# A change to a kernel

A Trainium2 kernel in raw Bass. Each change is traced through the code before it is run; then its result is given, and at the end why.

## The inputs

From the reference program:

~~~python
D_MODEL = 2048
BATCH = 1
SEQ = 256
DEPTH = 1
CTX_LEN = 256
GRID_W = 64
EPS = 1e-6
N_MOD = 6
CONV_DIM = 2048
CONV_WIDTH = 31
DN_HEADS = 16
DN_DK = 128
DN_DV = 128
DN_QK = DN_HEADS * DN_DK
DN_V = DN_HEADS * DN_DV
SHORT_CONV = 5
CHUNK = 64
PEER_HEADS = 8
PEER_KEYS = 128
PEER_EXPERTS = PEER_KEYS * PEER_KEYS
PEER_QDIM = 256
PEER_HALF = PEER_QDIM // 2
PEER_TOPK = 16
PEER_BLOCK = 128
COL_GLU = 2 * CONV_DIM
COL_QKV = 2 * DN_QK + DN_V
COL_Z = DN_V
COL_AB = 4 * DN_HEADS
COL_BR = 2 * D_MODEL
IN_COLS = COL_GLU + COL_QKV + COL_Z + COL_AB + COL_BR
BRANCH_WIDTH = 1024
N_BRANCH = 3
A_HEADS = 8
A_KEY = 128
A_VAL = BRANCH_WIDTH // A_HEADS
A_FDIM = A_HEADS * A_KEY
A_CHUNK = 64
B_HEADS = 8
B_HDIM = BRANCH_WIDTH // B_HEADS
B_CONV = 4
B_C = 8.0
C_HDIM = 64
C_HEADS = BRANCH_WIDTH // C_HDIM
C_GROUPS = 2
C_STATE = 128
C_CONV = 4
C_CHUNK = 128
C_CONV_DIM = BRANCH_WIDTH + 2 * C_GROUPS * C_STATE
IN_COLS_2 = sum(SPLITS)
_first_inputs = second_inputs
def setup_inputs(seed=0):
    out = dict(first_inputs(seed))
    for name, value in second_inputs(seed + 1).items():
        if name != "x":
            out[name + "_2"] = value
    return out
def setup_inputs(seed=0):
    import zlib
    import numpy as np
    out = dict(_drawn_inputs(seed))
    spreads = {}
    factors = {'conv_b': 3.73,
     'conv_ln_g': 2.973,
     'conv_ln_b': 5.666,
     'dn_norm_g': 3.004,
     'ssd_d_2': 28.961}
    for name, (base, spread) in spreads.items():
        noise = np.random.default_rng([zlib.crc32(name.encode()), seed]).standard_normal(out[name].shape)
        drawn = base * np.exp(spread * noise) if base else spread * noise
        out[name] = jnp.asarray(drawn.astype(out[name].dtype))
    for name, factor in factors.items():
        out[name] = (out[name] * factor).astype(out[name].dtype)
    return out
~~~

## The kernel

This version passes the check below. Parts that the changes do not touch are left out, as marked.

~~~python
import concourse.bass as bass
from concourse import mybir
from contextlib import ExitStack
P = 128
D = 2048
KT = D // P
L = 256
EPS = 1e-6
SLOTS = 4
HEADS = 16
SHORT = 5
WIDTH = 31
ROWW = 64
# ... lines 14 to 31 left out
def flat(ap):
    return ap.rearrange("p s c -> p (s c)")
class Core:
    def __init__(self, nc, ctx, inputs):
        self.nc, self.i = nc, inputs
        sb = lambda name, shape: ctx.enter_context(nc.sbuf_tensor(name, shape, F32))
        sem = lambda name: ctx.enter_context(nc.semaphore(name))
        at = -(-nc.sbuf_base // 32) * 32
        self.arena = sb("arena", [P, 200, L])
        self.rounded = [nc.alloc_sbuf_tensor_at(f"rounded{q}", [P, 4, L], F32R, offset=at + q * 4 * L * 4)
                        for q in range(50)]
        self.dt_raw = sb("dt_raw", [P, L])
        self.cols = sb("cols", [P, NCOLS])
        self.cst = sb("cst", [P, 2 * P])
        self.ident, self.ones = self.cst[:, 0:P], self.cst[:, P:2 * P]
        self.silu_c = sb("silu_c", [P, 32])
        self.mod_x, self.mod_c = sb("mod_x", [P, 96]), sb("mod_c", [P, 32])
        self.gain1, self.gain2 = sb("gain1", [P, 32]), sb("gain2", [P, 16])
        self.eps, self.neg_a = sb("eps", [P, 2]), sb("neg_a", [P, 1])
        self.gst = sb("gst", [P, 4, 2])[:]
        self.ps = [ctx.enter_context(nc.psum_tensor(f"bank{b}", [P, 512], F32)) for b in range(8)]
        self.iota = self.t(195, 1)[:, 0, 0:P]
# ... lines 54 to 58 left out
        self.tile_done, self.tile_out = sem("tile_done"), sem("tile_out")
        self.tokens_in, self.taps_in, self.eps_set = sem("tokens_in"), sem("taps_in"), sem("eps_set")
        self.raw_loaded = [sem(f"weights_in_raw{r}") for r in range(2)]
        self.hi_done, self.lo_done, self.half_done = sem("weights_hi"), sem("weights_lo"), sem("half_multiplied")
        self.saved = sem("x_saved")
        self.plain_loaded = [sem(f"plain_weights_in_raw{r}") for r in range(2)]
        self.inverse_out, self.rows_out, self.spilled = sem("inverse_blocks_out"), sem("decay_rows_out"), sem("spilled")
        self.keys_in = sem("peer_keys_in")
# ... lines 67 to 70 left out
    def sem(self, stage, name):
        if stage not in self.stage_sems:
            taken = self.stage_sems[stage] = []
            def finish():
                self.nc.clear_and_free_semaphores(taken)
                self.nc.all_engine_barrier()
            stage.callback(finish)
        self.stage_sems[stage].append(self.nc.alloc_semaphore(name))
        return self.stage_sems[stage][-1]
    def t(self, slot, n):
        return self.arena[:, slot:slot + n, :]
    def r(self, slot, n):
        return self.rounded[slot // 4][:, slot % 4:slot % 4 + n, :]
    def raw(self, r):
        return self.ring(r)
    def staged(self, part, b):
        return self.r(16 + 8 * b + 4 * part, 4).rearrange("p s c -> p (s c)")
# ... lines 88 to 104 left out
def linear(k, name, w, tiles, rhs, n, evac_on, evac, following=None, side=None, following3=None):
    nc = k.nc
    side = side or {}
    s0, e0 = k.seq, k.evacs
# ... lines 109 to 112 left out
        block = stage.enter_context(nc.Block())
# ... lines 114 to 153 left out
        def evacuate(eng):
            with eng.Fori(0, groups) as g:
                for r in range(SLOTS):
                    eng.wait_ge(k.tile_done, g * SLOTS + (s0 + r + 1))
                    evac(eng, g * SLOTS + r, k.ps[r][:, 0:n]).then_inc(k.tile_out, 1)
        if evac_on == "scalar":
            @block.scalar
            def _(act):
                evacuate(act)
                if "scalar" in side:
                    side["scalar"](act)
            if "vector" in side:
                @block.vector
                def _(dve):
                    side["vector"](dve)
        else:
            @block.vector
            def _(dve):
                evacuate(dve)
            if "scalar" in side:
                @block.scalar
                def _(act):
                    side["scalar"](act)
        if "gpsimd" in side:
            @block.gpsimd
            def _(pool):
                side["gpsimd"](pool)
    k.seq += tiles
    k.evacs += tiles
def split(k, name, src, hi, lo, slots=KT, saves=0):
    with ExitStack() as stage:
        high, low = k.sem(stage, f"{name}_high"), k.sem(stage, f"{name}_low")
        block = stage.enter_context(k.nc.Block())
        @block.scalar
        def _(act):
            if saves:
                act.wait_ge(k.saved, 16 * saves)
            for q in range(0, slots, 4):
                act.activation(k.r(hi + q, 4), k.t(src + q, 4), ACT.Copy).then_inc(high, 1)
        @block.vector
        def _(dve):
            for q in range(0, slots, 4):
                dve.wait_ge(high, q // 4 + 1)
                dve.tensor_tensor(k.r(lo + q, 4), k.t(src + q, 4), k.r(hi + q, 4), ALU.subtract).then_inc(low, 1)
# ... lines 198 to 227 left out
        sem = k.raw_loaded[r] if following is None else k.slot_loaded[r]
        sp.dma_start(k.ring(r), src[r]).then_inc(sem, 16)
def linear3(k, name, w, tiles, hi, lo, evac_on, evac, following3=None, side=None, pairs=False, following=None):
    nc = k.nc
    side = side or {}
    s, e0 = k.raws, k.evacs
# ... lines 234 to 236 left out
        block = stage.enter_context(nc.Block())
        @block.sync
        def _(sp):
            if "sync" in side:
                side["sync"](sp)
            load_raw(k, sp, w, tiles, s)
            load_next(k, sp, following, following3, s + tiles)
# ... lines 244 to 281 left out
        def _(act):
            def make(g, r, first):
                for q in range(2):
                    make_high(k, act, g, r, q, s, first)
            engine(act, make, evac_on == "scalar")
        @block.vector
        def _(dve):
            def make(g, r, first):
                for q in range(2):
                    make_low(k, dve, g, r, q, s)
            engine(dve, make, evac_on == "vector")
# ... lines 293 to 300 left out
        sem = lambda n: k.sem(stage, n)
# ... lines 302 to 305 left out
        block = stage.enter_context(nc.Block())
# ... lines 307 to 327 left out
        def _(pool):
            pool.memset(k.eps[:, 0:1], EPS).then_inc(k.eps_set, 1)
            pool.memset(k.eps[:, 1:2], P * EPS).then_inc(k.eps_set, 1)
        @block.scalar
        def _(act):
            act.wait_ge(k.eps_set, 2)
            act.wait_ge(cols_in, 32)
            act.activation(k.silu_c[:], k.cols[:, 0:32], ACT.Silu).then_inc(silu_done, 1)
            with act.Fori(0, NCH // 2) as pair:
                for a in range(2):
                    act.wait_ge(step, pair * 8 + 4 * (a + 1))
                    act.copy(rows_of(bass.ds(pair * 4 + 2 * a, 2)), k.ps[4 + a][0:2, 0:CH]).then_inc(kept, 1)
# ... lines 340 to 375 left out
def rms_norm(k, name, src, dst, tmp, n, parts, wait_tokens=False):
    nc = k.nc
    with ExitStack() as stage:
        sem = lambda s: k.sem(stage, f"{name}_{s}")
        squared, added, root, inverse, scaled, written = (sem(s) for s in (
            "squared", "added", "root", "inverse", "scaled", "written"))
        block = stage.enter_context(nc.Block())
# ... lines 383 to 399 left out
        def _(pe):
            for t in range(KT):
                pe.wait_ge(squared, t + 1)
                pe.matmul(k.ps[0][:, 0:n], k.ones[:], tmp(t % 2), start=(t == 0),
                          stop=(t == KT - 1)).then_inc(added, 1)
# ... lines 405 to 421 left out
    sums = [flat(k.t(176 + 2 * a, 2)) for a in range(2)]
# ... lines 423 to 496 left out
def channel_norm(k, name, tile, tiles, per_sum, n, scale, bias, tmp0, before=None, after=None, beside=None):
    nc = k.nc
    tmp = lambda r: k.t(tmp0 + 2 * r, 2).rearrange("p s c -> p (s c)")[:, 0:n]
    sums = 4 // per_sum
# ... lines 501 to 503 left out
        sem = lambda s: k.sem(stage, f"{name}_{s}")
        activated, squared, summed, root, inverse, scaled = (sem(s) for s in (
            "activated", "squared", "summed", "root", "inverse", "scaled"))
        block = stage.enter_context(nc.Block())
# ... lines 508 to 527 left out
        def _(pe):
            with pe.Fori(0, tiles // 4) as g:
                for r in range(4):
                    pe.wait_ge(squared, g * 4 + (r + 1))
                    mm = pe.matmul(bank(r)[:, 0:n], k.ones[:], tmp(r), start=(r % per_sum == 0),
                                   stop=(r % per_sum == per_sum - 1))
                    if r % per_sum == per_sum - 1:
                        mm.then_inc(summed, 1)
# ... lines 536 to 574 left out
def query_stage(k, w, hi, lo, w_next):
    nc = k.nc
    s, e0 = k.raws, k.evacs
    tiles = w.shape[0]
    halves = 2 * tiles
    x = lambda t: k.t(144 + t, 1)[:, 0, :]
    mean = k.t(196, 1)[:, 0, :]
    square = lambda t: k.t(197 + t % 2, 1)[:, 0, :]
    tmp = (192, 174)
    with ExitStack() as stage:
        sem = lambda n: k.sem(stage, f"query_{n}")
        summed, meaned, centred, squared, added, step, silued = (sem(n) for n in (
            "ln_summed", "ln_mean", "ln_centred", "ln_squared", "ln_added", "conv_step", "conv_kept"))
        block = stage.enter_context(nc.Block())
        @block.sync
        def _(sp):
            for j in range(2, tiles):
                sp.wait_ge(k.lo_done, 2 * (s + j - 2) + 2)
                sp.dma_start(k.raw(j % 2), w[j]).then_inc(k.raw_loaded[j % 2], 16)
            for r in range(2):
                sp.wait_ge(k.lo_done, 2 * (s + tiles - 2 + r) + 2)
                sp.dma_start(k.raw(r), w_next[r]).then_inc(k.plain_loaded[r], 16)
        @block.tensor
        def _(pe):
            for i in range(halves):
# ... lines 600 to 603 left out
                for m in range(8):
                    wh, wl = (k.staged(p, q)[:, m * P:(m + 1) * P] for p in range(2))
# ... lines 606 to 621 left out
        def _(act):
            def high(j, q):
                if q == 0:
                    act.wait_ge(k.raw_loaded[j % 2], 16 * ((s + j) // 2) + 16)
                act.wait_ge(k.half_done, 2 * (s + j) + q - 1)
                act.activation(k.staged(0, q), k.raw(j % 2)[:, q * 1024:(q + 1) * 1024], ACT.Copy).then_inc(k.hi_done, 1)
            def evacuate(j):
                act.wait_ge(k.half_done, 2 * (s + j + 1))
                act.copy(k.t(160 + j, 1)[:, 0, :], k.ps[j % 4][:, 0:L]).then_inc(k.tile_out, 1)
            def keep(n):
                p, b = n // 2, n % 2
                act.wait_ge(step, 10 * p + 9 + b)
                act.activation(k.t(80 + 2 * n, 2), k.t(tmp[n % 2], 2), ACT.Silu).then_inc(silued, 1)
# ... lines 635 to 658 left out
        def _(dve):
            def low(j, q):
                dve.wait_ge(k.hi_done, 2 * (s + j) + q + 1)
                dve.tensor_tensor(k.staged(1, q), k.raw(j % 2)[:, q * 1024:(q + 1) * 1024], k.staged(0, q),
                                  ALU.subtract).then_inc(k.lo_done, 1)
# ... lines 664 to 678 left out
def conv_stage(k, w, following3, scratch):
    nc = k.nc
    tiles = w.shape[0]
# ... lines 682 to 684 left out
    square = lambda n: k.t(184 + 2 * (n % 4), 2)
# ... lines 686 to 692 left out
    with ExitStack() as stage:
        sem = lambda n: k.sem(stage, f"conv_{n}")
# ... lines 695 to 698 left out
        sq_done, summed, root, inverse, norm_turned, norm_kept, norm_out, split_high, split_low = (sem(n) for n in (
# ... lines 700 to 703 left out
        block = stage.enter_context(nc.Block())
# ... lines 705 to 756 left out
        def _(pool):
            pool.memset(sign[0:32, :], 1.0).then_inc(sign_set, 1)
            pool.memset(sign[32:64, :], -1.0).then_inc(sign_set, 1)
        @block.tensor
        def _(pe):
            def sums(first, last):
# ... lines 763 to 822 left out
        def _(act):
            def evacuate(j):
                act.wait_ge(tile_ready, j + 1)
                act.copy(k.t(64 + j, 1)[:, 0, :], k.ps[j % 4][:, 0:L]).then_inc(tile_kept, 1)
            def keep(n):
                p, b = n // 2, n % 2
                slot, width, _w0, j = pairs[p][b]
                act.wait_ge(step, 10 * p + 9 + b)
                act.activation(k.t(slot + width * j, width), k.t(tmp[n % 4], width), ACT.Silu).then_inc(kept, 1)
# ... lines 832 to 842 left out
            for t in range(KT):
                act.wait_ge(ln_scaled, t + 1)
                act.activation(x(t), x(t), ACT.Silu, bias=k.col("ln_b")[:, t:t + 1],
                               scale=k.col("ln_g")[:, t:t + 1]).then_inc(ln_done, 1)
# ... lines 847 to 969 left out
def delta_prepare(k, w, hi, lo, slot_of, following3, scratch):
    nc = k.nc
    s, e0 = k.raws, k.evacs
    tiles = w.shape[0]
# ... lines 974 to 991 left out
    halves = 2 * tiles
    with ExitStack() as stage:
        sem = lambda n: k.sem(stage, f"prep_{n}")
# ... lines 995 to 1000 left out
        block = stage.enter_context(nc.Block())
# ... lines 1002 to 1051 left out
        def _(pe):
# ... lines 1053 to 1062 left out
            for i in range(halves):
# ... lines 1064 to 1067 left out
                for m in range(8):
                    wh, wl = (k.staged(p, q)[:, m * P:(m + 1) * P] for p in range(2))
# ... lines 1070 to 1078 left out
        def _(act):
            def high(j, q):
                if q == 0:
                    act.wait_ge(k.raw_loaded[j % 2], 16 * ((s + j) // 2) + 16)
                act.wait_ge(k.half_done, 2 * (s + j) + q - 1)
                act.activation(k.staged(0, q), k.raw(j % 2)[:, q * 1024:(q + 1) * 1024], ACT.Copy).then_inc(k.hi_done, 1)
            def evacuate(j):
                act.wait_ge(k.half_done, 2 * (s + j + 1))
                if j == 0:
                    act.wait_ge(k.spilled, 96)
                if j == 32:
                    for b in range(2):
                        act.wait_ge(m_out[b], 16 * HEADS // 2)
                        act.wait_ge(aq_out[b], 16 * HEADS // 2)
                act.copy(k.t(slot_of(j), 1)[:, 0, :], k.ps[j % 4][:, 0:L]).then_inc(k.tile_out, 1)
# ... lines 1094 to 1104 left out
            def differences(h, d):
# ... lines 1106 to 1108 left out
                for c in range(CHUNKS):
                    ins = act.activation(e[h % 2][:, d, c, :], grow[h % 2][:, d, c, :], ACT.Relu,
                                         bias=percol(k.gsum, h, c, d), scale=-1.0)
                if d == 1:
                    ins.then_inc(relu_done, 1)
            def decays(h, d):
                act.wait_ge(relu_done, h + 1)
                for c in range(CHUNKS):
                    ins = act.activation(e[h % 2][:, d, c, :], e[h % 2][:, d, c, :], ACT.Exp,
                                         bias=lnbeta(h, c, d), scale=-1.0)
# ... lines 1119 to 1154 left out
        def _(dve):
            def low(j, q):
                dve.wait_ge(k.hi_done, 2 * (s + j) + q + 1)
                dve.tensor_tensor(k.staged(1, q), k.raw(j % 2)[:, q * 1024:(q + 1) * 1024], k.staged(0, q),
                                  ALU.subtract).then_inc(k.lo_done, 1)
# ... lines 1160 to 1237 left out
def delta_scan(k, y_slot, gate_slot, z_slot, br_slot, scratch):
# ... lines 1239 to 1268 left out
    def corners(level, d, transposed):
        low = (d == 0) == transposed
# ... lines 1271 to 1273 left out
    with ExitStack() as stage:
        sem = lambda n: k.sem(stage, f"dn_{n}")
# ... lines 1276 to 1280 left out
        tr_ready, ksc_done, kneg_done, vtok_done, w_ready, o_ready, o_kept, gate_done, gated = (sem(n) for n in (
# ... lines 1282 to 1288 left out
        block = stage.enter_context(nc.Block())
        @block.sync
        def _(sp):
# ... lines 1292 to 1308 left out
            for h in range(HEADS):
# ... lines 1310 to 1332 left out
                if h == 0:
                    sp.dma_start(k.t(y_slot, 16), scratch["y"]).then_inc(y_in, 16)
# ... lines 1335 to 1466 left out
        def _(act):
            def keep(h, ready, kept, level, transposed, step, dst):
                act.wait_ge(ready[0], h + 1)
                corner(act, level, 0, transposed, h, step, dst).then_inc(kept[0], 1)
# ... lines 1471 to 1477 left out
            def gates(n):
                slot, func = ((gate_slot, ACT.Sigmoid), (z_slot, ACT.Silu), (br_slot, ACT.Sigmoid))[n // 4]
# ... lines 1480 to 1509 left out
        def _(pool):
            for x in (x5, x6):
                pool.memset(x.rearrange("p d c t -> p (d c t)"), 0.0).then_inc(zerox, 1)
        @block.vector
        def _(dve):
            def keep(h, ready, kept, level, transposed, step, dst):
                dve.wait_ge(ready[1], h + 1)
                corner(dve, level, 1, transposed, h, step, dst).then_inc(kept[1], 1)
            def scaled(h, dst, table, done):
# ... lines 1519 to 1531 left out
            def new_state(h, s):
                for d in range(2):
# ... lines 1534 to 1537 left out
                    else:
# ... lines 1539 to 1541 left out
                        dve.scalar_tensor_tensor(out=state[d], in0=state[d], scalar=percol(k.etot, h, c, d),
                                                 in1=bank(S[d])[:, 2, :], op0=ALU.mult, op1=ALU.add).then_inc(s_done[d], 1)
# ... lines 1544 to 1549 left out
            scaled(0, ksc[0], k.kdec, ksc_done)
            scaled(0, kneg, k.negegc, kneg_done)
# ... lines 1552 to 1558 left out
            for h in range(HEADS):
                n = h + 1
                w_kept_(h)
                if n < HEADS:
                    scaled(n, ksc[n % 2], k.kdec, ksc_done)
                new_state(h, 0)
                if n < HEADS:
                    keep(n, x5_ready, x5_kept, 5, True, X5, x5)
                    scaled(n, kneg, k.negegc, kneg_done)
# ... lines 1568 to 1571 left out
                    keep(n, z5_ready, z5_kept, 5, False, Z5, invt[n % 2])
                new_state(h, 2)
                if n < HEADS:
                    keep(n, x6_ready, x6_kept, 6, True, X6, x6)
                    keep(n, z6_ready, z6_kept, 6, False, Z6, invt[n % 2])
                outputs(h)
                if 5 <= h < 9:
                    q = h - 5
                    if q == 0:
                        dve.wait_ge(y_in, 16)
                    dve.wait_ge(gate_done, q + 1)
                    dve.tensor_tensor(k.t(y_slot + 4 * q, 4), k.t(y_slot + 4 * q, 4), k.t(gate_slot + 4 * q, 4),
                                      ALU.mult).then_inc(gated, 1)
def elementwise(k, name, ops):
    with ExitStack() as stage:
        finished = k.sem(stage, f"{name}_finished")
        block = stage.enter_context(k.nc.Block())
        @block.vector
# ... lines 1590 to 1595 stand in the diff
    nc = k.nc
    s, e0 = k.raws, k.evacs
    tiles = u.shape[0]
    UNITS = 2 * PEER_HEADS
    CHOOSE, TURN, PLACE = 56, 4, 64
    LAST = CHOOSE + TURN + PLACE
    row = lambda slot: k.t(slot, 1)[:, 0, :]
    keys = flat(k.t(key_slot, 8)).rearrange("p (f h n) -> p f h n", f=2, h=PEER_HEADS)
    scores = flat(k.t(score_slot, 16))
    i1, i2, wrow = row(197), row(198), row(199)
    i1t, i2t, wt = row(192), row(193), row(194)
    hot1, hot2 = (row(196 + m).rearrange("p (t n) -> p t n", n=P) for m in range(2))
    weights = k.t(w_slot, P)
    spare = w_slot + 32
    early, late = (lambda r: row(spare + r % 2)), (lambda r: row(198 + r % 2))
    work = [(193, 194, 196), (spare + 2, spare + 3, spare + 4)]
    with ExitStack() as stage:
        sem = lambda n: k.sem(stage, f"peer_{n}")
# ... lines 1614 to 1616 left out
        block = stage.enter_context(nc.Block())
        @block.sync
        def _(sp):
            def load(t0, g, r):
                sp.wait_ge(k.lo_done, g * (2 * SLOTS) + (2 * (s + t0 + r - 2) + 2))
                src = u[t0 + r] if isinstance(g, int) else u[bass.ds(g * SLOTS + (t0 + r), 1)].rearrange("a p n -> (a p) n")
                sp.dma_start(k.raw(r % 2), src).then_inc(k.raw_loaded[r % 2], 16)
            def spill(t0, g, r, buffer):
                sp.wait_ge(k.tile_out, g * SLOTS + (e0 + t0 + r + 1))
                dst = acts_dram[t0 + r] if isinstance(g, int) else acts_dram[
                    bass.ds(g * SLOTS + (t0 + r), 1)].rearrange("a p n -> (a p) n")
# ... lines 1628 to 1642 left out
            for r in range(2):
                sp.wait_ge(k.lo_done, 2 * (s + tiles - 2 + r) + 2)
                sp.dma_start(k.raw(r), v[r]).then_inc(k.raw_loaded[r], 16)
# ... lines 1646 to 1648 left out
            for r in range(SLOTS):
                sp.wait_ge(k.act_out[r % 2], 32)
                sp.dma_start(row(192 + r), acts_dram[r]).then_inc(k.act_in[r], 16)
        @block.tensor
        def _(pe):
            def score(first):
                pe.wait_ge(k.keys_in, 32)
                for b in range(first, first + 4):
                    if first:
                        pe.wait_ge(copied, b - 3)
                    tt, hp = b // 4, b % 4
# ... lines 1660 to 1665 left out
            def half(t0, g, r, q, first):
                if q == 0 and not first:
                    pe.wait_ge(k.tile_out, g * SLOTS + (e0 + t0 + r - 3))
                pe.wait_ge(k.lo_done, g * (2 * SLOTS) + (2 * (s + t0 + r) + q + 1))
                out = k.ps[r][:, 0:L]
                for m in range(8):
                    wh, wl = (k.staged(p, q)[:, m * P:(m + 1) * P] for p in range(2))
# ... lines 1673 to 1676 left out
                mm.then_inc(k.half_done, 1)
# ... lines 1678 to 1716 left out
        def _(act):
            def high(t0, g, r, q):
                if q == 0:
                    act.wait_ge(k.raw_loaded[r % 2], g * 32 + (16 * ((s + t0 + r) // 2) + 16))
                act.wait_ge(k.half_done, g * (2 * SLOTS) + (2 * (s + t0 + r) + q - 1))
                act.activation(k.staged(0, q), k.raw(r % 2)[:, q * 1024:(q + 1) * 1024], ACT.Copy).then_inc(k.hi_done, 1)
            def evacuate(t0, g, r, buffer, first=False):
                act.wait_ge(k.half_done, g * (2 * SLOTS) + 2 * (s + t0 + r + 1))
                if not first:
                    act.wait_ge(k.act_out[r % 2], g * 32 + 16 * ((t0 + r) // 2))
                act.activation(buffer(r), k.ps[r % 4][:, 0:L], ACT.Gelu_apprx_tanh).then_inc(k.tile_out, 1)
# ... lines 1728 to 1731 left out
            def keep(g, r):
                act.wait_ge(hots_read, g * (2 * SLOTS) + (2 * r + 2))
                at = bass.ds(g * SLOTS * 4 + 4 * r, 4)
                act.copy(weights[:, :, at].rearrange("p n t -> p t n"),
                         k.ps[4 + r % 2][:].rearrange("p (t n) -> p t n", n=P)).then_inc(kept, 1)
# ... lines 1737 to 1763 left out
            for r in range(SLOTS):
# ... lines 1765 to 1767 left out
                if r == 0:
                    act.wait_ge(tail, 1)
                    act.activation(wrow, row(194), ACT.Exp).then_inc(exp_done, 1)
# ... lines 1771 to 1784 left out
        def _(dve):
            def low(t0, g, r, q):
                dve.wait_ge(k.hi_done, g * (2 * SLOTS) + (2 * (s + t0 + r) + q + 1))
                dve.tensor_tensor(k.staged(1, q), k.raw(r % 2)[:, q * 1024:(q + 1) * 1024], k.staged(0, q),
                                  ALU.subtract).then_inc(k.lo_done, 1)
# ... lines 1790 to 1908 left out
def expert_output(k, v, act_slot, acts_dram, x_slot, gate, x_saved, following3):
    nc = k.nc
    s = k.raws
    tiles = v.shape[0]
    groups = tiles // SLOTS
    weights = k.t(act_slot, tiles)
    acts = lambda r: k.t(192 + r % SLOTS, 1)[:, 0, :]
    part = lambda m, r: k.r(196 + 2 * m + r % 2, 1)[:, 0, :]
    with ExitStack() as stage:
        added, weighted, a_high, a_low, x_in, kept, kept2, turned = (k.sem(stage, f"expert_{n}") for n in (
            "added", "acts_weighted", "acts_high", "acts_low", "x_in", "tokens0_kept", "tokens1_kept", "turned"))
        ytok = lambda tt: flat(k.t(act_slot + 8 * tt, 8))
        block = stage.enter_context(nc.Block())
# ... lines 1922 to 2018 left out
def save(k, slot, dram):
    with ExitStack() as stage:
        block = stage.enter_context(k.nc.Block())
        @block.sync
        def _(sp):
            sp.dma_start(dram, k.t(slot, KT)).then_inc(k.saved, 16)
def dt_product(k, h_slot):
    H = 16
    with ExitStack() as stage:
        w_in, dt_ready, kept = (k.sem(stage, f"dt_{n}") for n in ("weights_in", "ready", "kept"))
        block = stage.enter_context(k.nc.Block())
        wdt = flat(k.t(80, 1))
        @block.sync
        def _(sp):
            sp.dma_start(wdt, k.i["w_dt"]).then_inc(w_in, 16)
        @block.tensor
        def _(pe):
            pe.wait_ge(w_in, 16)
            for kt in range(KT):
                mm = pe.matmul(k.ps[0][0:H, 0:L], wdt[:, kt * H:(kt + 1) * H], k.t(h_slot + kt, 1)[:, 0, :],
                               start=(kt == 0), stop=(kt == KT - 1))
            mm.then_inc(dt_ready, 1)
        @block.scalar
        def _(act):
            act.wait_ge(dt_ready, 1)
            act.copy(k.dt_raw[0:H, :], k.ps[0][0:H, 0:L]).then_inc(kept, 1)
F_AT, BX_AT, Q_AT, I_AT, XBC_AT, ZA_AT, BZ_AT, CZ_AT = 64, 72, 80, 88, 96, 108, 116, 124
# ... lines 2046 to 2049 left out
def mixers(k, w, hi, lo, following3):
    nc = k.nc
    s, e0 = k.raws, k.evacs
    tiles = w.shape[0]
    halves = 2 * tiles
    H, G, SH, W = 8, 2, 16, 4
    wide = lambda slot, c: flat(k.t(slot + 4 * c, 4))
    tile = lambda slot, j: k.t(slot + j, 1)[:, 0, :]
    fs, t1s, keys, sums = F_AT, 148, 132, 140
    one = tile(172, 0)
# ... lines 2060 to 2091 left out
    with ExitStack() as stage:
        sem = lambda n: k.sem(stage, f"mix_{n}")
# ... lines 2094 to 2097 left out
        rgw_in, lam_a, lam_v, rg_conv, gated, sig, rg_a, rg_x, rg_r, rg_th, rg_root, rg_u, rg_h, rg_out = (sem(n) for n in (
            "rg_weights_in", "lam_act", "lam_dve", "rg_conv", "rg_gates_ready", "rg_sigmoids", "rg_act", "rg_x", "rg_r",
            "rg_th", "rg_root", "rg_u", "rg_h", "rg_out"))
        masks_in, turned, vtok_done, diff_done, e_done, qk_done, scored, masked, summed, off_ready, off_done, o_ready, o_done = (
            sem(n) for n in ("masks_in", "turned", "vtok_done", "diff_done", "e_done", "qk_done", "scored", "masked",
                             "summed", "off_ready", "off_done", "o_ready", "o_done"))
        z_silu, x_silu, ssd_conv, xs_turned, xdt_done, cb_ready, cb_done, row_ready, row_diff, row_exp, lm_done, y_ready, y_done = (
# ... lines 2105 to 2110 left out
        block = stage.enter_context(nc.Block())
# ... lines 2112 to 2129 left out
        def _(pool):
            pool.memset(one, 1.0).then_inc(ones_set, 1)
            for i in range(28):
                pool.wait_ge(masked, 4 + i + 1)
                if i >= 4:
                    pool.wait_ge(summed, i - 3)
                pool.tensor_tensor(diag[:, i % 4, :], diag[:, i % 4, :], tmp[i % 2], ALU.add).then_inc(summed, 1)
        @block.tensor
        def _(pe):
# ... lines 2139 to 2163 left out
            def v_turn():
                have(pe, 31)
                pe.wait_ge(sig, 16)
                for b in range(4):
                    for m in range(4):
                        tt, h = (4 * b + m) // H, (4 * b + m) % H
# ... lines 2170 to 2205 left out
            def x_turn():
                pe.wait_ge(x_silu, 2)
                pe.wait_ge(o_done, 8)
                for b in range(4):
                    tt, g = b // 2, b % 2
# ... lines 2211 to 2257 left out
            for i in range(halves):
# ... lines 2259 to 2263 left out
                for m in range(8):
                    wh, wl = (k.staged(p, half)[:, m * P:(m + 1) * P] for p in range(2))
# ... lines 2266 to 2305 left out
        def _(act):
            def high(j, half):
                if half == 0:
                    act.wait_ge(k.raw_loaded[j % 2], 16 * ((s + j) // 2) + 16)
                act.wait_ge(k.half_done, 2 * (s + j) + half - 1)
                act.activation(k.staged(0, half), k.raw(j % 2)[:, half * 1024:(half + 1) * 1024], ACT.Copy).then_inc(k.hi_done, 1)
            def evacuate(j):
                act.wait_ge(k.half_done, 2 * (s + j + 1))
                func = ACT.Sigmoid if j >= BEFORE_GATES + PLAIN_GATES else ACT.Copy
                act.activation(place(j), k.ps[j % 4][:, 0:L], func).then_inc(k.tile_out, 1)
# ... lines 2316 to 2342 left out
            def sigmoids(p, b):
# ... lines 2344 to 2347 left out
                for m, (dst, bias) in enumerate(((rs, "ba"), (igs, "bx"))):
                    act.activation(tile(dst, h), k.ps[4 + 2 * (p % 2) + b][:, m * L:(m + 1) * L], ACT.Sigmoid,
                                   bias=k.col(bias)[:, h:h + 1]).then_inc(sig, 1)
# ... lines 2351 to 2469 left out
        def _(dve):
            def low(j, half):
                dve.wait_ge(k.hi_done, 2 * (s + j) + half + 1)
                dve.tensor_tensor(k.staged(1, half), k.raw(j % 2)[:, half * 1024:(half + 1) * 1024], k.staged(0, half),
                                  ALU.subtract).then_inc(k.lo_done, 1)
# ... lines 2475 to 2498 left out
            def decay(c, step):
# ... lines 2500 to 2503 left out
                elif step == 1:
                    dve.wait_ge(dec_v, 2 * c + 1)
                    dve.tensor_tensor(ky, t1, f, ALU.subtract).then_inc(dec_v, 1)
            def scans(c, m):
                dve.wait_ge(ones_set, 1)
                for h in range(4 * c + 2 * m, 4 * c + 2 * m + 2):
                    dve.tensor_tensor_scan(tile(sums, h), one, tile(t1s, h), 0.0, ALU.mult, ALU.add).then_inc(scanned, 1)
            def lam_small():
# ... lines 2512 to 2514 left out
                dve.tensor_tensor(s1, s1, s2, ALU.add).then_inc(lam_v, 1)
# ... lines 2516 to 2518 left out
            def dt_small():
                dve.wait_ge(dt_a, 4)
                dve.scalar_tensor_tensor(out=dt, in0=dt, scalar=0.0, in1=dtmp, op0=ALU.max, op1=ALU.add).then_inc(dt_v, 1)
# ... lines 2522 to 2527 left out
            def rg_plus(c):
                dve.wait_ge(rg_a, 4 * c + 4)
                dve.wait_ge(rg_x, c + 1)
                dve.tensor_scalar(wide(xr, c), wide(ths, c), 1.0, None, ALU.add).then_inc(rg_r, 1)
            def rg_inverse(h):
                dve.wait_ge(rg_r, 2)
                dve.reciprocal(tile(xr, h), tile(xr, h)).then_inc(rg_r, 1)
# ... lines 2535 to 2540 left out
            def rg_scan(first):
                dve.wait_ge(rg_a, 16)
                for h in range(first, first + 2):
                    dve.wait_ge(rg_u, h // 4 + 1)
                    dve.tensor_tensor_scan(tile(ths, h), tile(as_, h), tile(igs, h), 0.0, ALU.mult, ALU.add).then_inc(rg_h, 1)
            halved = lambda ap, w_: ap.rearrange("p (n b w) -> p n b w", b=2, w=w_)
            def level(l, c, step):
# ... lines 2548 to 2550 left out
                if step == 0:
# ... lines 2552 to 2555 left out
                    dve.tensor_tensor(right(es), right(sums), mid, ALU.subtract).then_inc(diff_done, 1)
# ... lines 2557 to 2562 left out
            def mask(n, c):
                for b in (2 * c, 2 * c + 1):
# ... lines 2565 to 2569 left out
                    if i >= 2:
                        dve.wait_ge(summed, i - 1)
# ... lines 2572 to 2574 left out
            def xdts(first):
                for b in range(first, first + 2):
                    tt, g = b // 2, b % 2
# ... lines 2578 to 2587 left out
            def row_diffs(h):
                dve.wait_ge(row_ready, h + 1)
# ... lines 2590 to 2592 left out
                dve.tensor_scalar(lm[h % 2][:, L:384], k.ps[4 + h % 2][:, P:L], ccol[:, 1, h:h + 1], 0.0,
                                  ALU.subtract, ALU.min).then_inc(row_diff, 1)
# ... lines 2595 to 2597 left out
            def y_kept(h):
                at = slice(64 * (h % 2), 64 * (h % 2) + 64)
                dve.wait_ge(y_ready, h + 1)
                dve.scalar_tensor_tensor(out=oc(h // 2)[at, :], in0=xs(h // 2)[at, :], scalar=k.col("ssd_d")[at, h // 2:h // 2 + 1],
                                         in1=k.ps[6 + h % 2][at, 0:L], op0=ALU.mult, op1=ALU.add).then_inc(y_done, 1)
# ... lines 2603 to 2610 left out
            def h_inverse(h):
                dve.wait_ge(hroot, h // 2 + 1)
                at = hrs(h // 2)[:, L * (h % 2):L * (h % 2) + L]
                dve.reciprocal(at, at).then_inc(hinverse, 1)
# ... lines 2615 to 2622 left out
            def c_inverse(g):
                dve.wait_ge(croot, g + 1)
                dve.reciprocal(crs(g), crs(g)).then_inc(cinverse, 1)
# ... lines 2626 to 2629 left out
            def low_part(b, c, need):
                dve.wait_ge(split_high, need)
                x = k.t(OUT_LO[b] + 4 * c, 4)
                dve.tensor_tensor(k.r(OUT_LO[b] + 4 * c, 4), x, k.r(OUT_HI[b] + 4 * c, 4), ALU.subtract).then_inc(split_low, 1)
            rg, sc = rg_conv_(), ssd_conv_()
            for i in range(halves):
                low(i // 2, i % 2)
                if i == 9:
                    dve.tensor_scalar(dt, k.dt_raw[0:SH, :], k.col("ssd_dtb")[0:SH, :], None, ALU.add).then_inc(dt_v, 1)
# ... lines 2639 to 2716 left out
def program(nc, inputs, out):
    with ExitStack() as ctx:
        k = Core(nc, ctx, inputs)
        i = inputs
        def one(slot, count):
            return lambda j: k.t(slot, count)[:, bass.ds(j, 1), :].rearrange("p s c -> p (s c)")
        def fixed(slot):
            return lambda kt: k.t(slot + kt, 1)[:, 0, :]
        def rounded(slot):
            return lambda kt: k.r(slot + kt, 1)[:, 0, :]
        x1_saved = nc.dram_tensor("x1_saved", (P, KT, L), F32).ap()
# ... lines 2728 to 2732 left out
        def keep(slot, count, func=ACT.Copy):
            def evac(act, j, ps):
                return act.activation(one(slot, count)(j), ps, func)
            return evac
        w_in = i["w_in"]
        prologue(k, w_in)
        rms_norm(k, "norm1", lambda t: k.x_ctx(slice(0, 2 * L))[:, t, :],
                 lambda t, a: k.t(32 + t + (16 if a else 0), 1)[:, 0, :],
                 lambda b: k.t(96 + 2 * b, 2).rearrange("p s c -> p (s c)"), 2 * L,
                 [(0, L, k.gain1[:, 0:16], k.mod_x[:, 0:16]), (L, 2 * L, k.gain1[:, 16:32], k.mod_c[:, 0:16])],
# ... lines 2743 to 2745 left out
            sp.dma_start(k.t(194, 1)[:, 0, 0:48 * SHORT], i["taps5"]).then_inc(k.taps_in, 16)
        split(k, "split_h", 32, 160, 176)
        linear3(k, "gate", w_in[0:16], 16, rounded(160), rounded(176), "scalar", keep(64, 16, ACT.Sigmoid),
                w_in[16:18], side={"sync": load_taps})
        linear3(k, "glu", w_in[16:32], 16, rounded(160), rounded(176), "vector",
                lambda dve, j, ps: dve.tensor_tensor(one(64, 16)(j), ps, one(64, 16)(j), ALU.mult),
                following=w_in[32:36])
        linear(k, "kv", w_in[32:64], 32, k.hx, 2 * L, "scalar",
               lambda act, j, ps: act.copy(k.t(80, 64)[:, bass.ds(j * 2, 2), :].rearrange("p s c -> p (s c)"), ps),
               side=grid_conv_side(k), following3=w_in[64:66])
        split(k, "split_q", 32, 64, 176)
        query_stage(k, w_in[64:80], rounded(64), rounded(176), i["w_conv_out"])
        conv_stage(k, i["w_conv_out"], w_in[80:82], scratch)
        delta_prepare(k, w_in[80:128], rounded(48), rounded(32), lambda j: 112 + j if j < 32 else 32 + j, i["w_dn_out"],
                      scratch)
        delta_scan(k, 144, 112, 128, 64, scratch)
        o, z, br = one(160, 16), one(128, 16), one(64, 16)
# ... lines 2763 to 2792 stand in the diff
        rms_norm(k, "final1", fixed(32), lambda t, a: fixed(32)(t), lambda b: k.t(80 + b, 1)[:, 0, :], L,
                 [(0, L, k.col("final_g"), None)])
        rms_norm(k, "norm_2", fixed(32), lambda t, a: fixed(48)(t), lambda b: k.t(80 + b, 1)[:, 0, :], L,
                 [(0, L, k.col("norm_w"), None)])
        save(k, 32, x2_saved)
        dt_product(k, 48)
        split(k, "split_h3", 48, 32, 48, saves=2)
        wo2 = i["w_out_2"]
        mixers(k, w2, rounded(32), rounded(48), wo2[0:2])
        def load_x2(sp):
            sp.dma_start(k.t(32, 16), x2_saved).then_inc(k.tokens_in, 16)
        for b in range(3):
            gate = lambda j, b=b: flat(k.t(GATE_AT[b], 16)[:, bass.ds(j * 2, 2), :])
            linear3(k, f"out{b}", wo2[8 * b:8 * b + 8], 8, rounded(OUT_HI[b]), rounded(OUT_LO[b]), "vector",
                    lambda dve, j, ps, gate=gate: dve.tensor_tensor(gate(j), ps, gate(j), ALU.mult),
                    wo2[8 * b + 8:8 * b + 10] if b < 2 else None, pairs=True,
                    side={"sync": load_x2} if b == 0 else None)
        with ExitStack() as stage:
# ... lines 2811 to 2817 stand in the diff
        rms_norm(k, "final2", fixed(32), lambda t, a: fixed(32)(t), lambda b: k.t(64 + b, 1)[:, 0, :], L,
                 [(0, L, k.col("final_w"), None)])
        with ExitStack() as stage:
            stored = k.sem(stage, "stored")
            block = stage.enter_context(nc.Block())
            @block.sync
            def _(sp):
                sp.dma_start(out, k.t(32, 16)).then_inc(stored, 16)
                sp.wait_ge(stored, 16)
def _weights(w, kt=KT):
    import numpy as np
    w = np.asarray(w)
    n = w.shape[1] // P
    return np.ascontiguousarray(w.reshape(kt, P, n, P).transpose(2, 1, 0, 3)).reshape(n, P, kt * P)
def _channels(x):
    import numpy as np
    x = np.asarray(x)
    return np.ascontiguousarray(x.T.reshape(-1, P, x.shape[0]).transpose(1, 0, 2))
# ... lines 2836 to 2847 left out
def layouts(v):
# ... lines 2849 to 2852 left out
    z, ab, br = w_in[:, 10240:12288], w_in[:, 12288:12352], w_in[:, 12352:16448]
# ... lines 2854 to 2910 left out
~~~

## The check

Each version is built for the chip and then run in the instruction-level simulator with its race detector on. The run must end, and the outputs must be finite and agree with the reference within bounds. A version can fail by a data race, a semaphore race, a deadlock, NaN or inf, wrong values, a read of memory that it has not written, or a refusal by the build. The simulator fills memory that was never written with NaN and refuses most reads of bytes that still belong to an earlier tile. The race detector takes semaphore waits and drains, with what follows from them, as order. Queue order serves between TensorE's matmuls and transposes, except in the row-tile case below; on another engine it does not order a compute instruction's write after an earlier compute instruction's read, whatever the distance. It also counts as data races, when nothing orders them, two engines on one PSUM bank and 32-partition quadrant, reads included; two matmuls from different row tiles of one tiling mode into one bank and quadrant; and two Pool instructions in which different Q7 cores both read or both write the same 16 partitions, the cores being counted from each operand's start partition. A wait on an engine's compute instruction covers its earlier compute instructions. Most reads of SBUF or PSUM bytes last written under another tensor's name are refused, padding included.

## Change 1, to the kernel above

~~~diff
--- before.py
+++ after.py
@@ -1590,6 +1590,160 @@
         def _(dve):
             for op in ops:
                 op(dve).then_inc(finished, 1)
+def output_stage(k, weights, o_hi, o_lo, br_slot, y_slot, x_slot, following3, x_saved):
+    nc = k.nc
+    s, e0 = k.raws, k.evacs
+    tiles = 48
+    halves = 2 * tiles
+    w = lambda j: weights[j // 16][j % 16]
+    tile = lambda slot, j: k.t(slot + j, 1)[:, 0, :]
+    M_HI, M_LO, X1, T_HI, T_LO, SQ, Q = 80, 64, 96, 32, 48, 112, 64
+    inverse = k.gst[:, 0, :]
+    with ExitStack() as stage:
+        sem = lambda n: k.sem(stage, f"outs_{n}")
+        x_in, gated, merged, m_high, m_low, x_done, squared, spread, summed, root, inverted, row_ready, scaled, t_high, t_low = (
+            sem(n) for n in ("x_in", "gated", "merged", "m_high", "m_low", "x_done", "squared", "prescaled", "summed", "root",
+                             "inverted", "row_ready", "scaled", "t_high", "t_low"))
+        block = stage.enter_context(nc.Block())
+        @block.sync
+        def _(sp):
+            sp.dma_start(k.t(x_slot, 16), k.i["x"]).then_inc(x_in, 16)
+            for j in range(2, tiles):
+                sp.wait_ge(k.lo_done, 2 * (s + j - 2) + 2)
+                sp.dma_start(k.raw(j % 2), w(j)).then_inc(k.raw_loaded[j % 2], 16)
+                if j == 35:
+                    sp.wait_ge(x_done, KT)
+                    sp.dma_start(x_saved, k.t(X1, 16)).then_inc(k.saved, 16)
+                    sp.wait_ge(k.half_done, 2 * (s + 32))
+                    sp.dma_start(flat(k.t(80, 8)), k.i["peer_keys"]).then_inc(k.keys_in, 16)
+                    sp.dma_start(k.iota, k.i["cst"][:, 256 + 16 * P:256 + 17 * P]).then_inc(k.keys_in, 16)
+            load_next(k, sp, None, following3, s + tiles)
+            sp.wait_ge(k.saved, 16)
+        @block.tensor
+        def _(pe):
+            def sums(m):
+                pe.wait_ge(squared, m + 1)
+                for tt in range(2):
+                    mm = pe.matmul(k.ps[4 + tt][:, 0:1], tile(SQ, m % 4)[:, tt * P:(tt + 1) * P], k.ones[:, 0:1],
+                                   start=(m == 0), stop=(m == KT - 1))
+                mm.then_inc(summed, 1)
+            def spread_row():
+                pe.wait_ge(inverted, 1)
+                for tt in range(2):
+                    mm = pe.matmul(k.ps[6][:, tt * P:(tt + 1) * P], inverse[:, tt:tt + 1].broadcast_to([P, P]), k.ident[:],
+                                   start=True, stop=True)
+                mm.then_inc(row_ready, 1)
+            for i in range(halves):
+                j, q = i // 2, i % 2
+                if i == 64:
+                    sums(14)
+                    sums(15)
+                    spread_row()
+                if q == 0 and j >= 4:
+                    pe.wait_ge(k.tile_out, e0 + j - 3)
+                pe.wait_ge(k.lo_done, 2 * (s + j) + q + 1)
+                hi, lo = ((lambda kt: k.r(o_hi + kt, 1)[:, 0, :]), (lambda kt: k.r(o_lo + kt, 1)[:, 0, :])) if j < 16 else (
+                    (lambda kt: k.r(M_HI + kt, 1)[:, 0, :]), (lambda kt: k.r(M_LO + kt, 1)[:, 0, :])) if j < 32 else (
+                    (lambda kt: k.r(T_HI + kt, 1)[:, 0, :]), (lambda kt: k.r(T_LO + kt, 1)[:, 0, :]))
+                out = k.ps[j % 4][:, 0:L]
+                for m in range(8):
+                    wh, wl = (k.staged(p, q)[:, m * P:(m + 1) * P] for p in range(2))
+                    kt = 8 * q + m
+                    if j == 16:
+                        pe.wait_ge(m_low, kt + 1)
+                    if j == 32:
+                        pe.wait_ge(t_low, kt + 1)
+                    pe.matmul(out, wh, hi(kt), start=(kt == 0), stop=False)
+                    pe.matmul(out, wh, lo(kt), start=False, stop=False)
+                    mm = pe.matmul(out, wl, hi(kt), start=False, stop=(kt == KT - 1))
+                mm.then_inc(k.half_done, 1)
+                if 37 <= i < 64 and i % 2:
+                    sums((i - 37) // 2)
+        @block.scalar
+        def _(act):
+            def high(j, q):
+                if q == 0:
+                    act.wait_ge(k.raw_loaded[j % 2], 16 * ((s + j) // 2) + 16)
+                act.wait_ge(k.half_done, 2 * (s + j) + q - 1)
+                act.activation(k.staged(0, q), k.raw(j % 2)[:, q * 1024:(q + 1) * 1024], ACT.Copy).then_inc(k.hi_done, 1)
+            def merged_high(m):
+                act.wait_ge(merged, m + 1)
+                act.activation(k.r(M_HI + m, 1), k.t(M_LO + m, 1), ACT.Copy).then_inc(m_high, 1)
+            def square(m):
+                act.wait_ge(x_done, m + 1)
+                if m >= 4:
+                    act.wait_ge(summed, m - 3)
+                act.activation(tile(SQ, m % 4), tile(X1, m), ACT.Square).then_inc(squared, 1)
+            def prescale(m):
+                act.activation(tile(T_LO, m), tile(X1, m), ACT.Identity, scale=k.gain2[:, m:m + 1]).then_inc(spread, 1)
+            def evacuate(m):
+                act.wait_ge(k.half_done, 2 * (s + 32 + m + 1))
+                act.activation(tile(Q, m), k.ps[m % 4][:, 0:L], ACT.Copy).then_inc(k.tile_out, 1)
+            for i in range(halves):
+                high(i // 2, i % 2)
+                if i % 2 == 0 and 4 <= i < 36:
+                    merged_high((i - 4) // 2)
+                if i % 2 == 0 and 36 <= i < 66:
+                    square((i - 36) // 2)
+                if i % 2 and 37 <= i < 66:
+                    prescale((i - 37) // 2)
+                if i == 65:
+                    square(15)
+                    for tt in range(2):
+                        act.wait_ge(summed, KT)
+                        act.activation(inverse[:, tt:tt + 1], k.ps[4 + tt][:, 0:1], ACT.Sqrt, bias=k.eps[:, 0:1],
+                                       scale=1.0 / D).then_inc(root, 1)
+                    prescale(15)
+                    for m in range(KT):
+                        act.wait_ge(scaled, m // 4 + 1)
+                        act.activation(k.r(T_HI + m, 1)[:, 0, :], tile(T_LO, m), ACT.Identity,
+                                       bias=k.mod_x[:, 48 + m:49 + m]).then_inc(t_high, 1)
+                if i >= 67 and i % 2:
+                    evacuate((i - 67) // 2)
+            evacuate(15)
+        @block.vector
+        def _(dve):
+            def low(j, q):
+                dve.wait_ge(k.hi_done, 2 * (s + j) + q + 1)
+                dve.tensor_tensor(k.staged(1, q), k.raw(j % 2)[:, q * 1024:(q + 1) * 1024], k.staged(0, q),
+                                  ALU.subtract).then_inc(k.lo_done, 1)
+            def merge(m):
+                dve.wait_ge(k.half_done, 2 * (s + m + 1))
+                dve.tensor_tensor(tile(br_slot, m), k.ps[m % 4][:, 0:L], tile(br_slot, m), ALU.mult).then_inc(k.tile_out, 1)
+                dve.wait_ge(k.tile_out, e0 + m + 1)
+                dve.tensor_tensor(tile(br_slot, m), tile(br_slot, m), tile(y_slot, m), ALU.add).then_inc(merged, 1)
+            def merged_low(m):
+                dve.wait_ge(m_high, m + 1)
+                dve.tensor_tensor(k.r(M_LO + m, 1), k.t(M_LO + m, 1), k.r(M_HI + m, 1), ALU.subtract).then_inc(m_low, 1)
+            def residual(m):
+                if m == 0:
+                    dve.wait_ge(x_in, 16)
+                dve.wait_ge(k.half_done, 2 * (s + 16 + m + 1))
+                dve.scalar_tensor_tensor(out=tile(X1, m), in0=k.ps[m % 4][:, 0:L], scalar=k.mod_x[:, m + 32:m + 33],
+                                         in1=tile(x_slot, m), op0=ALU.mult, op1=ALU.add).then_inc(x_done, 1)
+                dve.nop().then_inc(k.tile_out, 1)
+            for i in range(halves):
+                low(i // 2, i % 2)
+                if i % 2 and 3 <= i < 35:
+                    merge((i - 3) // 2)
+                if i % 2 == 0 and 4 <= i < 36:
+                    merged_low((i - 4) // 2)
+                if i % 2 and 35 <= i < 67:
+                    residual((i - 35) // 2)
+                if i == 65:
+                    dve.wait_ge(root, 2)
+                    dve.reciprocal(inverse, inverse).then_inc(inverted, 1)
+                    dve.wait_ge(row_ready, 1)
+                    dve.wait_ge(spread, KT)
+                    row = k.ps[6][:, 0:L].unsqueeze(1).broadcast_to([P, 4, L])
+                    for c in range(4):
+                        dve.tensor_tensor(k.t(T_LO + 4 * c, 4), k.t(T_LO + 4 * c, 4), row, ALU.mult).then_inc(scaled, 1)
+                        for m in range(4 * c, 4 * c + 4):
+                            dve.wait_ge(t_high, m + 1)
+                            dve.scalar_tensor_tensor(out=k.r(T_LO + m, 1)[:, 0, :], in0=tile(T_LO, m), scalar=k.mod_x[:, 48 + m:49 + m],
+                                                     in1=k.r(T_HI + m, 1)[:, 0, :], op0=ALU.add, op1=ALU.subtract).then_inc(t_low, 1)
+    k.raws += tiles
+    k.evacs += tiles
 PEER_HEADS = 8
 TOPK = 16
 def expert_input(k, u, hi, lo, q_slot, key_slot, score_slot, w_slot, acts_dram, v):
@@ -2763,30 +2917,9 @@
         channel_norm(k, "onorm", o, 16, 1, L, 1.0 / P, k.eps[:, 0:1], 48,
                      after=lambda dve, j: dve.scalar_tensor_tensor(
                          out=o(j), in0=o(j), scalar=k.col("dn_g"), in1=z(j), op0=ALU.mult, op1=ALU.mult))
-        def load_x(sp):
-            sp.dma_start(k.t(32, 16), i["x"]).then_inc(k.tokens_in, 16)
         split(k, "split_o", 160, 176, 160)
-        linear3(k, "dn_out", i["w_dn_out"], 16, rounded(176), rounded(160), "vector",
-               lambda dve, j, ps: dve.tensor_tensor(br(j), ps, br(j), ALU.mult), i["w_out"], side={"sync": load_x})
-        elementwise(k, "merge", [lambda dve, q=q: dve.tensor_tensor(k.t(64 + 4 * q, 4), k.t(64 + 4 * q, 4),
-                                                                    k.t(144 + 4 * q, 4), ALU.add) for q in range(4)])
-        x1 = one(32, 16)
-        def add_mixer(dve, j, ps):
-            dve.wait_ge(k.tokens_in, 48)
-            return dve.scalar_tensor_tensor(out=x1(j), in0=ps, scalar=k.mod_x[:, bass.ds(j + 32, 1)], in1=x1(j),
-                                            op0=ALU.mult, op1=ALU.add)
-        split(k, "split_y", 64, 80, 64)
-        linear3(k, "w_out", i["w_out"], 16, rounded(80), rounded(64), "vector", add_mixer, i["peer_w_q"])
-        save(k, 32, x1_saved)
-        rms_norm(k, "norm2", fixed(32), lambda t, a: fixed(48)(t), lambda b: k.t(80 + b, 1)[:, 0, :], L,
-                 [(0, L, k.gain2, k.mod_x[:, 48:64])])
         u, v = i["peer_u"], i["peer_v"]
-        def load_keys(sp):
-            sp.dma_start(flat(k.t(80, 8)), i["peer_keys"]).then_inc(k.keys_in, 16)
-            sp.dma_start(k.iota, i["cst"][:, 256 + 16 * P:256 + 17 * P]).then_inc(k.keys_in, 16)
-        split(k, "split_t", 48, 32, 48, saves=1)
-        linear3(k, "peer_q", i["peer_w_q"], 16, rounded(32), rounded(48), "scalar", keep(64, 16), u[0:2],
-                side={"sync": load_keys})
+        output_stage(k, (i["w_dn_out"], i["w_out"], i["peer_w_q"]), 176, 160, 64, 144, 32, u[0:2], x1_saved)
         expert_input(k, u, rounded(32), rounded(48), 64, 80, 176, 64, acts_saved, v)
         w2 = i["w_in_2"]
         expert_output(k, v, 64, acts_saved, 32, k.mod_x[:, 80:96], x1_saved, w2[0:2])
@@ -2811,7 +2944,7 @@
             block = stage.enter_context(nc.Block())
             @block.vector
             def _(dve):
-                dve.wait_ge(k.tokens_in, 64)
+                dve.wait_ge(k.tokens_in, 48)
         for b in range(3):
             elementwise(k, f"add{b}", [lambda dve, q=q, b=b: dve.tensor_tensor(
                 k.t(32 + 4 * q, 4), k.t(32 + 4 * q, 4), k.t(GATE_AT[b] + 4 * q, 4), ALU.add) for q in range(4)])
~~~

### Trace

1. The hunks, in order.
 - Hunk 1 adds `output_stage`: one block with 48 tiles (96 halves) over `w_dn_out`, `w_out` and `peer_w_q`. Besides the raw and staged buffers, it touches arena slots 32-47 (x, then T_HI), 48-63 (T_LO), 64-79 (br, M_LO, Q), 80-95 (M_HI, keys), 96-111 (X1), 112-115 (squares), 144-159 (y), 160-191 (o parts), 195 (iota) and `gst`. It uses banks 0-3 for tiles, 4-5 for sums and 6 for the row, with 15 stage semaphores, `tile_out`, `half_done`, `hi_done`, `lo_done`, `raw_loaded`, `saved` and `keys_in`.
 - Hunk 2 removes the separate dn_out, merge, split_y, w_out, save, norm2, split_t and peer_q stages and calls the new one.
 - Hunk 3 lowers the last `tokens_in` wait from 64 to 48.

2. Shared counters. The three removed `linear3` calls covered 16 tiles each; `k.raws += tiles` and `k.evacs += tiles` add 48. Tiles 0 and 1 of `w_dn_out` are preloaded through `delta_prepare`'s `following3`, as the old stage needed. The loop `range(2, tiles)` loads the rest, and `load_next(..., None, following3, s + tiles)` keeps the parameter order `following, following3`. Its body is left out.

3. tokens_in. The removed `load_x` brought 16, and the removed `add_mixer` waited for 48, so 32 came before it. Now only `load_x2` adds 16, giving 48. x in the new stage uses its own `x_in`, waited by `residual(0)`. The new constant is right.

4. Staging ring. ACT `high` at half i waits `half_done >= 2s+i-1`, so halves up to i-2 are read before `staged(0, q)` is rewritten. DVE `low` follows `hi_done`. SP overwrites a raw buffer only after both lows of tile j-2. No overwrite of live data.

5. Phase one. DVE at i=3 runs `merge(0)`: it waits `half_done` 2s+2, reads bank 0, increments `tile_out`, waits for it at e0+1, then adds y and increments `merged`. The wait closes the same-engine read-after-write. ACT at i=4 rounds slot 64 into 80, and DVE at i=4 waits `m_high` 1 and writes `k.r(64,1)`. Last trip: `merge(15)` at i=33, `merged_high(15)` and `merged_low(15)` at i=34.
 Can PE block that? Half 32 needs only `m_low` 8, produced at DVE i=18. High 34 needs `half_done` 2s+33, which half 32 supplies. Then `m_low` reaches 16 and half 33 goes on. No cycle.

6. Names. M_LO is read as arena by ACT and DVE, where `merge` wrote it as arena; it is rewritten as rounded and read by PE as rounded. Q then rewrites 64-79 as arena, after `half_done >= 2(s+33)`, past the last M_LO matmul (half 63). Good.

7. Phase two. `residual(m)` runs at DVE i=35+2m and waits `half_done` 2s+34+2m; its inputs are PSUM, the scalar column and x in SBUF. `dve.nop().then_inc(k.tile_out, 1)` is suspicious: the Trainium skill's PSUM page says an increment on a trailing nop is not a completion signal. Can PE overwrite the bank while DVE reads it? Tile 20+m starts at half 40+2m, and before its first matmul PE also waits `lo_done >= 2s+41+2m`. That increment is on DVE's real `tensor_tensor` of low 40+2m, issued after `residual(m)`; a wait on an engine's compute instruction covers its earlier compute instructions, and the DVE queue is strict FIFO. For m=0: half 40 waits low 40, and the read was at i=35. For m=12: half 64 waits low 64, and the read was at i=59. For m=15: half 70, read at 65. The bank is protected without the nop.

8. Sum of squares. ACT `square(m)` at i=36+2m waits `x_done` m+1. PE runs `sums(m)` after half 37+2m; the last in the loop is sums(13) at i=63, then sums(14) and sums(15) before half 64. Slot 112+m%4 is reused after `summed` m-3. Banks 4 and 5 each hold one group, so one group's start clears nothing of the other's or of banks 0-3. Stationary is a 128-token slice, moving `ones[:, 0:1]`, output [128, 1]: one total per token.

9. The turn at i=64-65, where a cycle would sit. PE after half 63 waits `squared` 15. High 64 needs 2s+63, high 65 needs 2s+64; both are met by half 63. `square(15)` follows `x_done` 16, from DVE i=65 after low 65. PE then runs sums(15), making `summed` 16; ACT takes two Sqrts, `root` 2; DVE inverts, `inverted`; PE spreads, `row_ready`; ACT meanwhile runs prescale(15), making `spread` 16 (prescale 0-14 at odd i 37-65, plus one). DVE scales chunk 0, ACT writes T_HI 0-3 on `scaled` 1, DVE writes T_LO 0-3 on `t_high` 1-4, then chunk 1. The cycle suspicion closes on `act.wait_ge(scaled, m // 4 + 1)`.

10. Arithmetic of the row. `inverse[:, tt:tt+1].broadcast_to([P, P])` as stationary against `ident` gives out[m, n] = inverse[n], in columns tt·128. The second `start=True` in bank 6 clears bits only; neither group accumulates later. T = x·gain·inverse + mod; high is its rounding, low is (T_LO + mod) - high. ACT's fused add with scale 1 and DVE's add form the same fp32 sum. This equals norm2 followed by the split. DVE's read of T_LO after its own multiply is ordered through `t_high`.

11. Overwrites there. T_HI covers x slots 32-47: ACT writes after `scaled` 1, which follows all residual reads in DVE order. T_LO's previous user, onorm at 48, ended with its block. `gst` is rewritten by Sqrt before it is read.

12. Phase three. ACT `evacuate(m)` runs at i=67+2m up to m=14, then once after the loop. PE tile 36 (half 72) waits e0+33, given by evacuate(0) at i=67. `tile_out` increments by DVE reach e0+32 before any `t_low`, and ACT's begin only after half 65, which waited for `t_low`. Different engines' increments therefore cannot meet the same wait.

13. SP at j=35. The load of tile 35 waits for low 67, after the turn; then `x_done` 16 is already met and X1 is saved. Keys go to 80-87 after `half_done` 2(s+32), past M_HI's last read by PE; DVE's reads of M_HI precede it through `m_low`. Iota goes to slot 195, untouched by this stage. `sp.wait_ge(k.saved, 16)` finishes the save before `expert_input` may reuse 96-111. `split_h3` with `saves=2` still totals 32.

14. Legality and clears. PSUM is touched by PE, ACT and DVE only; no DVE op has two PSUM tensor inputs. DMAs stay in SBUF and DRAM. The stage semaphores are cleared after the block exits, since `finish` is registered first and runs last. `gated` is allocated and unused, which is harmless.

15. Weighing. No printed line leaves a fault. The riskiest access is PE's rewrite of banks 0-3 after the nop-signalled residual read; it closes on `pe.wait_ge(k.lo_done, 2 * (s + j) + q + 1)`. What remains is builder acceptance of the nop and the broadcast stationary operand, and left-out helper bodies. The forecast is that the version passes.

Verdict before the run: it passes the check (chance of passing: 84 in 100).

### Result

The version passed the check. It also gave the right result on a Trainium2 chip.

## Why change 1 passed

A near version deadlocked:

~~~text
DeadlockException: Deadlock detected!
simulate(): machine quiescent with 5 timeline(s) still parked — deadlock:
  The program has branches, so an instruction said to be still to come may never run.
  Core 0: DVE is stuck at I-33777 (UnconditionalBranch): tokens_in (Sem106) is 48 and must be >= 64. Everything found on this core that adds to it has run; SP I-32105 (DMACopy, kernel.py:2936) is the last in program order.
[cut]
~~~

From that version to this one:

~~~diff
--- before.py
+++ after.py
@@ -2945,5 +2945,5 @@
             @block.vector
             def _(dve):
-                dve.wait_ge(k.tokens_in, 64)
+                dve.wait_ge(k.tokens_in, 48)
         for b in range(3):
             elementwise(k, f"add{b}", [lambda dve, q=q, b=b: dve.tensor_tensor(
~~~

`tokens_in` is shared by stages far apart, so moving one DMA off it changes a distant wait. The removed `load_x` added 16 to it, and the removed `add_mixer` waited for 48, so 32 came from earlier. `output_stage` loads x on its own semaphore: `.then_inc(x_in, 16)`, met by `dve.wait_ge(x_in, 16)` in `residual(0)`. Only `load_x2` adds to `tokens_in` afterwards, so the total is 48, and `dve.wait_ge(k.tokens_in, 48)` asks for exactly that.

The near version differs only in asking for 64. Its message reads `tokens_in (Sem106) is 48 and must be >= 64` and says that everything found that adds to it has run: the wait asked for the 16 that moved away.

The other risk is `dve.nop().then_inc(k.tile_out, 1)`. The Trainium skill's PSUM page says such an increment can fire before the engine's work ends. The bank is kept safe by `pe.wait_ge(k.lo_done, 2 * (s + j) + q + 1)`: tile 20+m starts at half 40+2m and waits for a DVE subtract issued after `residual(m)` at i=35+2m. The check's rule that a wait on an engine's compute instruction covers its earlier compute instructions makes that order. A version without this cover is not run.

The trace in hindsight. The forecast was right. Step 3 decided the case the near version exposes, with the count 32 + 16 = 48, the value in the message. Step 7 closed the nop with the low-part wait; the recount holds for m=0 (35 before 40), m=12 (59 before 64) and m=15 (65 before 70). Step 2 leaned on the left-out body of `load_next`, and the raw ring's placement in step 4 is left out too. The simulator pass settles for the checker the doubts of step 15: the builder takes the nop and the broadcast stationary operand, and the left-out helpers fit. The separate chip run gave the right result, one run that proves no timing margin.

To carry over. When a rewrite moves a DMA from a semaphore shared between stages to a local one, recount every later absolute wait on the shared one. Where a nop signals that a PSUM bank is free, find a wait or an explicit drain that covers the read, for example a wait on a later compute instruction of that engine.
